# Start-up: the first v load is split, and the first attention load is ordered behind part of it

A Trainium2 kernel in Tile, reviewed for correctness before it was run.

## The reference

~~~python
import numpy as np
def setup_inputs():
    batch, n_heads, seq, head_dim = 8, 12, 1024, 64
    return {
        "attn_weights": np.random.randn(batch, n_heads, seq, seq).astype(np.float32),
        "v": np.random.randn(batch, n_heads, seq, head_dim).astype(np.float32),
    }
def reference(attn_weights: np.ndarray, v: np.ndarray) -> np.ndarray:
    return np.einsum('bhqs,bhsd->bhqd', attn_weights, v).astype(np.float32)
import numpy as _np_drawn
_drawn = setup_inputs
def setup_inputs():
    _np_drawn.random.seed(5946337)
    return _drawn()
~~~

## The kernel before

This version passed the check below.

~~~python
from contextlib import ExitStack
import concourse.bass as bass
import concourse.tile as tile
from concourse import bass_utils, mybir
from concourse.bass import ds, ts
from concourse._compat import with_exitstack
@with_exitstack
def kernel_body(
    ctx: ExitStack,
    tc: tile.TileContext,
    attn_weights: bass.AP,
    v: bass.AP,
    out: bass.AP,
):
    nc = tc.nc
    fp32 = mybir.dt.float32
    bf16 = mybir.dt.bfloat16
    PE, DVE, ACT = (getattr(mybir.EngineType, x) for x in ("PE", "DVE", "Activation"))
    B, H, Q, S = attn_weights.shape
    D = v.shape[-1]
    NH = B * H
    P = 128
    VH = 4
    VP = P // VH
    G = Q // VP // 2
    GH = G // 2
    HP = P // 2
    KW = S // (2 * P)
    SB = S // P
    VB = S // VP // SB
    NV = NH // VH
    NU = 2 * NV
    BURST = 8
    HELD_FROM = NV - 8
    BY_SYNC = NV - 4
    RING = 5
    NO = 2 * RING
    HALVED = (0, NU - 2, NU - 1)
    def slot(q):
        return q % NO
    attn_q = attn_weights.rearrange("b (hq four) (p r) s -> (b hq) (four p) (r s)", four=VH, p=VP)
    out_q = out.rearrange("b (hq four) (p r) d -> (b hq) (four p) (r d)", four=VH, p=VP)
    out_2 = out.rearrange("b h q d -> (b h) q d").rearrange(
        "(hq two four) (p r) d -> hq (four p) two (r d)", two=2, four=VH, p=VP
    )
    v_2 = v.rearrange("b h q d -> (b h) q d").rearrange(
        "(hq two four) (p r) d -> hq (four p) two (r d)", two=2, four=VH, p=VP
    )
    def on_dve(g):
        return g % 8 in (0, 2, 4, 5, 7)
    def count_of(g):
        return sum(on_dve(x) == on_dve(g) for x in range(g + 1))
    PER_DVE = sum(on_dve(g) for g in range(G))
    PER_ACT = G - PER_DVE
    with tc.tile_critical(no_gpsimd_drain=True):
        sem = tc.alloc_semaphore
        sb = lambda name, shape, dt: nc.alloc_sbuf_tensor(name, shape, dt).ap()
        ident = sb("ident", [P, P], fp32)
        spread = sb("spread", [P, VB, P], bf16)
        abf = [sb(f"abf{i}", [P, G, S], bf16) for i in range(2)]
        at = sb("at", [P, G, KW, P, 2], bf16)
        vr = sb("vr", [P, 2, VB, SB * D], bf16)
        vbf = sb("vbf", [P, SB, VH, D], bf16)
        ot = sb("ot", [P, GH, P], fp32)
        osb = sb("osb", [P, NO, 2 * G, D], fp32)
        v32 = osb[:, ds(NO - 2, 2)].rearrange("p n r d -> p (n r d)")
        bank = [nc.alloc_psum_tensor(f"bank{i}", [P, 512], fp32).ap() for i in range(8)]
        pt = [b.rearrange("p (k j) -> p k j", k=KW) for b in bank[:4]]
        po = bank[4:6]
        px = bank[6:8]
        s_abf = [sem(f"s_abf{i}") for i in range(2)]
        s_second = {n: sem(f"s_second{n}") for n in HALVED}
        s_v0, s_v = sem("s_v0"), sem("s_v")
        s_osb, s_held, s_end = sem("s_osb"), sem("s_held"), sem("s_end")
        s_t = {True: sem("s_t_dve"), False: sem("s_t_act")}
        s_sp = [sem("s_sp_dve"), sem("s_sp_act")]
        s_m = [sem("s_m_dve"), sem("s_m_act")]
        s_back = sem("s_back")
        s_cp = [sem(f"s_cp{g}") for g in range(G - 4)]
        s_last = [sem("s_last_dve"), sem("s_last_act")]
        s_ot = [sem(f"s_ot{h}") for h in range(2)]
        s_vbf = [sem(f"s_vbf{h}") for h in range(2)]
        s_out, s_fin = sem("s_out"), [sem("s_fin0"), sem("s_fin1")]
        s_memset, s_const, s_vr = sem("s_memset"), sem("s_const"), sem("s_vr")
        s_half, s_free = sem("s_half"), sem("s_free")
        pe = nc.tensor
        def transpose_g(a, g, n):
            if g >= 4:
                pe.wait_ge(s_cp[g - 4], n)
            words = a[:, g].bitcast(fp32).rearrange("p (c k) -> p k c", k=KW)
            for k in range(KW):
                last = pe.matmul(
                    out=pt[g % 4][:, k],
                    lhsT=words[:, k],
                    rhs=ident,
                    is_transpose=True,
                    start=(k == 0),
                    stop=(k == KW - 1),
                )
            last.then_inc(s_t[on_dve(g)])
        def spread_v(two, banks):
            for h, ps in enumerate(banks):
                rows = ds(h * VP, VP)
                for b in range(VB):
                    last = pe.matmul(
                        out=ps,
                        lhsT=spread[rows, b],
                        rhs=vr[rows, two, b],
                        start=(b == 0),
                        stop=(b == VB - 1),
                    )
                last.then_inc(s_sp[h % 2])
        def transpose_back(parts=((0, 4, px[0]), (4, 4, px[1]))):
            for j0, jn, ps in parts:
                for j in range(jn):
                    last = pe.matmul(
                        out=ps[:, ds(j * P, P)],
                        lhsT=ot[:, j0 + j],
                        rhs=ident,
                        is_transpose=True,
                        start=(j == 0),
                        stop=(j == jn - 1),
                    )
                last.then_inc(s_back)
        def multiply(outs, h, half):
            n = 0
            for kw in range(KW):
                for par in range(2):
                    last = pe.matmul(
                        out=outs,
                        lhsT=vbf[:, 2 * kw + par, h],
                        rhs=at[:, ds(half * GH, GH), kw, ds(h * VP, VP), par],
                        start=(n == 0),
                        stop=(n == SB - 1),
                    )
                    n += 1
            return last
        def wait_both(s, n):
            for x in s:
                pe.wait_ge(x, n)
        def pe_unit(i, n, loaded, it):
            pe.wait_ge(*loaded)
            for g in range(G):
                if g == GH:
                    pe.wait_ge(s_half, n)
                transpose_g(abf[i], g, n)
            wait_both(s_ot, n)
            if i == 0:
                pe.wait_ge(s_vr, it)
                odd = pe.snap((it - 1) % 2)
                with pe.If(odd > 0):
                    spread_v(1, po + px)
                with pe.Else():
                    spread_v(0, po + px)
                wait_both(s_vbf, it * 2)
            transpose_back()
            wait_both(s_last, n)
            for hp in range(2):
                for h in range(2):
                    for half in range(2):
                        outs = po[hp][ds(half * D, D), ds(h * GH * VP, GH * VP)]
                        last = multiply(outs, 2 * hp + h, half)
                last.then_inc(s_m[hp])
        pe.wait_ge(s_const, 1 + VH)
        with nc.Fori(1, NV + 1, 1, engines=(PE,)) as it:
            loaded = pe.snap(it * 16)
            second = pe.snap(it * 2)
            first = pe.snap(second - 1)
            pe_unit(0, first, (s_abf[0], loaded), it)
            pe_unit(1, second, (s_abf[1], loaded), it)
        wait_both(s_ot, NU + 1)
        transpose_back()
        def engine(dve):
            eng = nc.vector if dve else nc.scalar
            copy = nc.vector.tensor_copy if dve else nc.scalar.copy
            per = PER_DVE if dve else PER_ACT
            e = 0 if dve else 1
            def spread_copy(h, ps, count):
                eng.wait_ge(s_sp[e], count)
                copy(
                    out=vbf[:, :, h], in_=ps.rearrange("p (k d) -> p k d", k=SB)
                ).then_inc(s_vbf[e])
            def back_copy(rows, j0, jn, ps, count):
                eng.wait_ge(s_back, count)
                return copy(
                    out=rows.rearrange("p (half j) d -> p j half d", half=2)[:, ds(j0, jn)],
                    in_=ps[:, ds(0, jn * P)].rearrange("p (j half d) -> p j half d", half=2, d=D),
                )
            def back_copies(rows, count, free=None):
                if free is not None:
                    eng.wait_ge(s_free, free)
                for k in range(2):
                    last = back_copy(rows, 4 * k, 4, px[k], count + k + 1)
                last.then_inc(s_out)
            def copy_g(g, count):
                eng.wait_ge(s_t[dve], count)
                ins = copy(
                    out=at[:, g].rearrange("c k j two -> c (k j two)"),
                    in_=bank[g % 4].bitcast(bf16),
                )
                if g < G - 4:
                    ins.then_inc(s_cp[g])
                elif g == (G - 1 if dve else G - 2):
                    ins.then_inc(s_last[e])
            def product(count):
                eng.wait_ge(s_m[e], count)
                copy(
                    out=ot.rearrange("c j (h p) -> c h j p", h=VH)[:, ds(2 * e, 2)],
                    in_=po[e].rearrange("c (h j p) -> c h j p", h=2, j=GH),
                ).then_inc(s_ot[e])
            mine = [g for g in range(G) if on_dve(g) == dve]
            def unit(n, base, rows, free):
                of_t, of_sp, of_back, of_m = base
                for g in mine:
                    copy_g(g, of_t + (n * per + count_of(g)))
                if n % 2 == 0:
                    spread_copy(e, po[e], of_sp + (n + 1))
                    spread_copy(2 + e, px[e], of_sp + (n + 2))
                if not dve:
                    back_copies(rows, of_back + 2 * n, free)
                product(of_m + (n + 1))
            un = 2 if dve else 4
            with nc.Fori(1, 2 * NV // un + 1, 1, engines=(DVE if dve else ACT,)) as it:
                base = [eng.snap(it * (un * k) - un * k) for k in (per, 1, 2, 1)]
                if not dve:
                    free = eng.snap(it + 0)
                    this = eng.snap((it - 1) % RING * 2)
                    last = eng.snap((it + (RING - 2)) % RING * 2)
                for n in range(un):
                    rows = None
                    if not dve:
                        at_slot = last + 1 if n == 0 else this + (n - 1) // 2
                        rows = osb[:, ds(at_slot, 1), ds((n - 1) % 2 * G, G)].rearrange(
                            "p one r d -> p (one r) d"
                        )
                    unit(n, base, rows, free if n == 1 and not dve else None)
            k = 1 - e
            rows = osb[:, slot(NV - 1), ds(G, G)]
            back_copy(rows, 4 * k, 4, px[k], 2 * NU + k + 1).then_inc(s_fin[k])
        nc.vector.memset(ident, 0.0).then_inc(s_memset)
        nc.vector.memset(spread, 0.0).then_inc(s_memset)
        for h in range(2):
            nc.vector.memset(ot[:, :, ds(h * HP, HP)], 0.0).then_inc(s_ot[h])
        nc.vector.wait_ge(s_v0, 16 * 4)
        nc.vector.tensor_copy(out=vr.rearrange("p two b x -> p (two b x)"), in_=v32).then_inc(s_vr, 2)
        engine(True)
        engine(False)
        pool = nc.gpsimd
        def load_attn(n):
            pieces = [(0, GH), (GH, GH)] if n in HALVED else [(0, G)]
            for g0, gn in pieces:
                pool.dma_start(
                    out=abf[n % 2][:, ds(g0, gn)].rearrange("p g s -> p (g s)"),
                    in_=attn_q[n // 2][:, ds((n % 2 * G + g0) * S, gn * S)],
                ).then_inc(s_abf[n % 2] if g0 == 0 else s_second[n], 16)
        def load_v(iv):
            pool.dma_start(
                out=vr.rearrange("p two b x -> p two (b x)"), in_=v_2[iv]
            ).then_inc(s_v, 16)
        def store(q, fours, eng, done):
            eng.wait_ge(s_out, 2 * (q + fours) + 1)
            at_slot = osb[:, ds(slot(q), fours)].rearrange("p n r d -> p n (r d)")
            eng.dma_start(
                out=out_2[q // 2] if fours == 2 else out_q[q],
                in_=at_slot if fours == 2 else at_slot[:, 0],
                **({"single_packet": True} if eng is pool else {}),
            ).then_inc(done, 16)
        load_attn(0)
        load_attn(1)
        pool.wait_ge(s_memset, 2)
        pool.affine_select(
            out=ident,
            in_=ident,
            compare_op=mybir.AluOpType.not_equal,
            fill=1.0,
            base=0,
            pattern=[[-1, P]],
            channel_multiplier=1,
        ).then_inc(s_const)
        for h in range(VH):
            pool.wait_ge(s_const, h + 1)
            pool.affine_select(
                out=spread[ds(h * VP, VP)],
                in_=spread[ds(h * VP, VP)],
                compare_op=mybir.AluOpType.not_equal,
                fill=1.0,
                base=0,
                pattern=[[1, VB], [-1, P]],
                channel_multiplier=VB,
            ).then_inc(s_const)
        for n in range(NU - 2):
            q, i = n // 2, n % 2
            if i == 0 and q % 2 == 1 and q + 1 < NV:
                for s in s_sp:
                    pool.wait_ge(s, 2 * q + 2)
                load_v((q + 1) // 2)
            pool.wait_ge(s_t[True], (n + 1) * PER_DVE)
            load_attn(n + 2)
            if i == 0 and q % BURST == 0 and 0 < q <= HELD_FROM:
                for k in range(q - BURST, q, 2):
                    store(k, 2, pool, s_osb)
            if i == 1 and q % BURST == 1 and 1 < q:
                pool.wait_ge(s_osb, 16 * (q // 2))
                pool.sem_inc(s_free, BURST // 2)
        for q in range(HELD_FROM, BY_SYNC, 2):
            store(q, 2, pool, s_held)
        pool.drain()
        v32_2 = v32.rearrange("p (two x) -> p two x", two=2)
        for two, p0, pn in ((0, 0, P), (1, 0, 96), (1, 96, 22), (1, 118, 10)):
            nc.sync.dma_start(
                out=v32_2[ds(p0, pn), two], in_=v_2[0][ds(p0, pn), two]
            ).then_inc(s_v0, 16)
        nc.sync.sem_inc(s_free, RING)
        def relay(to, of, n, by=1):
            nc.sync.wait_ge(of, n)
            nc.sync.sem_inc(to, by)
        relay(s_half, s_second[0], 16)
        relay(s_half, s_abf[1], 16)
        with nc.Fori(1, NV // 2, 1, engines=(mybir.EngineType.SP,)) as it:
            four, eight = (nc.sync.snap(it * x) for x in (32, 16))
            for n in range(4):
                relay(s_half, s_abf[n % 2], four + 16 * (n // 2))
                if n == 2:
                    relay(s_vr, s_v, eight, 2)
        for n in HALVED[1:]:
            relay(s_half, s_second[n], 16)
        store(NV - 4, 2, nc.sync, s_end)
        store(NV - 2, 1, nc.sync, s_end)
        rows = osb[:, slot(NV - 1)].rearrange("p (u half j) d -> p u half j d", u=2, half=2)
        outs = out_q[NV - 1].rearrange("p (u half j d) -> p u half j d", u=2, half=2, j=GH)
        nc.sync.wait_ge(s_out, NU)
        nc.sync.dma_start(out=outs[:, 0], in_=rows[:, 0]).then_inc(s_end, 16)
        for k in range(2):
            nc.sync.wait_ge(s_fin[k], 1)
            js = ds(4 * k, 4)
            nc.sync.dma_start(out=outs[:, 1, :, js], in_=rows[:, 1, :, js]).then_inc(s_end, 16)
        nc.sync.wait_ge(s_osb, 16 * (HELD_FROM // 2))
        nc.sync.wait_ge(s_held, 16 * (BY_SYNC - HELD_FROM) // 2)
        nc.sync.wait_ge(s_end, 16 * 5)
_INS = ['attn_weights', 'v']
_OUTS = [((8, 12, 1024, 64), 'float32')]
def kernel(**inputs):
    import numpy as _np
    import concourse.bacc as _bacc
    import concourse.tile as _tile
    from concourse import mybir as _mybir
    from concourse.bass_utils import run_bass_kernel_spmd as _run
    nc = _bacc.Bacc("TRN2", target_bir_lowering=False, num_devices=1)
    arrays, args = {}, []
    for name in _INS:
        a = _np.ascontiguousarray(inputs[name])
        if a.dtype.kind in "iu":
            a = a.astype(_np.int64)
        arrays[f"in_{name}_dram"] = a
        args.append(nc.dram_tensor(f"in_{name}_dram", a.shape, _mybir.dt.from_np(a.dtype), kind="ExternalInput").ap())
    for i, (shape, dtype) in enumerate(_OUTS):
        dt = _mybir.dt.from_np(_np.dtype(dtype))
        args.append(nc.dram_tensor(f"out_{i}_dram", shape, dt, kind="ExternalOutput").ap())
    with _tile.TileContext(nc) as tc:
        kernel_body(tc, *args)
    r = _run(nc, [arrays], core_ids=[0])
    got = tuple(r.results[0][f"out_{i}_dram"] for i in range(len(_OUTS)))
    return got[0]
~~~

## The change

The kernel computes attention weights times v for 96 heads, four heads at a time, with attention rows cast to bf16 by DMAs from the Pool queue and the first v tiles brought in by the sync queue. The change gives the head of the first v load precedence over the large attention loads. The first 64 partitions of v's first half become their own DMA on a new semaphore `s_v0_ahead`, and Pool waits for it before `load_attn(0)`. DVE waits for this piece and for the four remaining pieces before it casts v into `vr`.

~~~diff
--- before.py
+++ after.py
@@ -69,9 +69,9 @@
         po = bank[4:6]
         px = bank[6:8]
         s_abf = [sem(f"s_abf{i}") for i in range(2)]
         s_second = {n: sem(f"s_second{n}") for n in HALVED}
-        s_v0, s_v = sem("s_v0"), sem("s_v")
+        s_v0_ahead, s_v0, s_v = sem("s_v0_ahead"), sem("s_v0"), sem("s_v")
         s_osb, s_held, s_end = sem("s_osb"), sem("s_held"), sem("s_end")
         s_t = {True: sem("s_t_dve"), False: sem("s_t_act")}
         s_sp = [sem("s_sp_dve"), sem("s_sp_act")]
         s_m = [sem("s_m_dve"), sem("s_m_act")]
@@ -240,8 +240,9 @@
         nc.vector.memset(ident, 0.0).then_inc(s_memset)
         nc.vector.memset(spread, 0.0).then_inc(s_memset)
         for h in range(2):
             nc.vector.memset(ot[:, :, ds(h * HP, HP)], 0.0).then_inc(s_ot[h])
+        nc.vector.wait_ge(s_v0_ahead, 16)
         nc.vector.wait_ge(s_v0, 16 * 4)
         nc.vector.tensor_copy(out=vr.rearrange("p two b x -> p (two b x)"), in_=v32).then_inc(s_vr, 2)
         engine(True)
         engine(False)
@@ -264,8 +265,9 @@
                 out=out_2[q // 2] if fours == 2 else out_q[q],
                 in_=at_slot if fours == 2 else at_slot[:, 0],
                 **({"single_packet": True} if eng is pool else {}),
             ).then_inc(done, 16)
+        pool.wait_ge(s_v0_ahead, 16)
         load_attn(0)
         load_attn(1)
         pool.wait_ge(s_memset, 2)
         pool.affine_select(
@@ -305,12 +307,12 @@
         for q in range(HELD_FROM, BY_SYNC, 2):
             store(q, 2, pool, s_held)
         pool.drain()
         v32_2 = v32.rearrange("p (two x) -> p two x", two=2)
-        for two, p0, pn in ((0, 0, P), (1, 0, 96), (1, 96, 22), (1, 118, 10)):
+        for two, p0, pn in ((0, 0, HP), (0, HP, HP), (1, 0, 96), (1, 96, 22), (1, 118, 10)):
             nc.sync.dma_start(
                 out=v32_2[ds(p0, pn), two], in_=v_2[0][ds(p0, pn), two]
-            ).then_inc(s_v0, 16)
+            ).then_inc(s_v0 if two or p0 else s_v0_ahead, 16)
         nc.sync.sem_inc(s_free, RING)
         def relay(to, of, n, by=1):
             nc.sync.wait_ge(of, n)
             nc.sync.sem_inc(to, by)
~~~

## The check

The check is the build for the chip, then a run in the instruction-level simulator with its race detector on. The run must end, and the outputs must be finite and agree with the reference within bounds. The ways it can end:

A. it passes
B. a data race: two accesses to the same memory (SBUF, PSUM or DRAM) that nothing orders, a PSUM bank conflict among them
C. a semaphore race: a wait that different increments can meet, or an increment or clear that is not ordered with a wait and can change what the wait sees
D. deadlock or hang: instructions wait on each other for ever, whether the build finds the cycle, the simulator stops, or the run times out
E. NaN or inf turns up in an output or on the way
F. wrong values: finite, but they differ from the reference by more than the check allows
G. a read of memory that was never written or still holds another tile's data, or an access out of bounds
H. the build refuses the kernel: no space, an operand or instruction that the hardware rules do not allow, or a check of the builder such as low-precision accumulation
I. the chip stops the program with an error

## The review, before the run

**Semaphore counts, by hand.** The list is now `(0, 0, HP), (0, HP, HP), (1, 0, 96), (1, 96, 22), (1, 118, 10)`. The choice `s_v0 if two or p0 else s_v0_ahead` sends only the first entry to `s_v0_ahead`. Entry two has `p0 = 64`, and the last three have `two = 1`, so all four go to `s_v0`.

The totals are therefore 16 on `s_v0_ahead` and 64 on `s_v0`. The waits are `wait_ge(s_v0_ahead, 16)` on Pool and DVE, and `wait_ge(s_v0, 16 * 4)` on DVE. Each wait asks for the whole total of its semaphore, so no partial mix of DMAs can satisfy it. That matters because, per the Trainium skill page "DMA: Bandwidth & Descriptors", an intermediate count does not tell which bytes have landed. Neither semaphore is used in a loop or cleared.

**Deadlock at the start.** Pool's first instruction now blocks on SP. In SP's own stream the five v DMAs come first, with no wait before them. The `pool.drain()` written above them belongs to Pool, and the Fori blocks written earlier name PE, DVE or ACT only. The first DMA needs only DRAM `v` and untouched `osb`, so it completes unaided.

DVE's memsets precede its new wait and depend on nothing. Pool then issues `load_attn(0)` and `load_attn(1)`, and goes on to `s_memset`. SP's later relays on `s_second[0]` and `s_abf[1]` come after all five v DMAs. No cycle exists.

**Coverage of `v32`.** Half 0 is partitions 0–63 and 64–127. Half 1 is 0–95, 96–117 and 118–127. Every partition of both 2048-element halves is written once, with no overlap. The DVE cast into `vr` reads nothing unwritten.

**Cast against its writers.** DVE waits on both semaphores in program order before `tensor_copy(out=vr..., in_=v32)`. Omitting the `s_v0_ahead` wait would have been a race on 64 partitions; the line is there.

**Reuse of `osb` slots 8 and 9.** `v32` is the last two slots of `osb`. In ACT's first trip, `last = (1 + 3) % 5 * 2 = 8`, so unit 0 writes slot 9 very early. That write waits on `s_back`. PE's `transpose_back` follows `pe.wait_ge(s_vr, it)`, and `s_vr` is raised by the cast. The write therefore follows the read, and transitively all five DMAs. This chain is unchanged.

**Other semaphores whose timing shifts.**
- `s_vr`: DVE's increment of 2 precedes the first SP relay. That relay needs `load_v`, which waits for `s_sp` at 4, and PE's second spread needs `s_vr >= 2`.
- `s_free`: SP adds 5, then Pool adds 4 at q = 9 and at q = 17, making 13. ACT needs at most 12. Pool's additions follow stores that already needed SP's 5.
- `s_const`: Pool still gives 1 + 4, and PE waits for 5. It merely comes later.
- `s_abf`, `s_second`, `s_half`: the same DMAs and relays in the same order.

**PSUM.** No matmul or evacuation changes. The spread into `po + px` and the back transposes keep the same waits, so a later start cannot remove an ordering.

**Build matters.** `HP = 64` is defined above its use. The new slices are of the form the old 96-partition slice already used, and the fp32 to fp32 load stays legal on the sync queue. One more semaphore brings the kernel's explicit ones to roughly 45 of the 256 on the core, of which some are reserved. Consecutive waits already occur elsewhere, as in `wait_both`. The Pool wait before a cast DMA matches the loop's `s_t` wait before `load_attn(n + 2)`.

**Numerics.** The values and the order of accumulation are the same as before.

**Least trusted place.** The routing condition and the matching literal `16 * 4` deserve the least trust, since five DMAs now share two semaphores. The count 16 + 64 agrees with the waits. The cost is only a later start for the attention stream.

Chances: A 95%, B 1%, C 1%, D 1%, E 0.3%, F 0.4%, G 0.3%, H 0.8%, I 0.2%.

Forecast: A.

## The result

The version passed the check.

## An earlier try

An earlier version of this change failed with a semaphore race:

~~~text
SemaphoreRace: Pool (I-702) waits for semaphore $105 s_v0 >= 16, which can be met by SP (I-877) (incremented it to 16) and also by SP (I-881) (incremented it to 80): on hardware the wait may pass after either.
~~~

From that version to this one:

~~~diff
--- before.py
+++ after.py
@@ -70,7 +70,7 @@
         px = bank[6:8]
         s_abf = [sem(f"s_abf{i}") for i in range(2)]
         s_second = {n: sem(f"s_second{n}") for n in HALVED}
-        s_v0, s_v = sem("s_v0"), sem("s_v")
+        s_v0_ahead, s_v0, s_v = sem("s_v0_ahead"), sem("s_v0"), sem("s_v")
         s_osb, s_held, s_end = sem("s_osb"), sem("s_held"), sem("s_end")
         s_t = {True: sem("s_t_dve"), False: sem("s_t_act")}
         s_sp = [sem("s_sp_dve"), sem("s_sp_act")]
@@ -241,7 +241,8 @@
         nc.vector.memset(spread, 0.0).then_inc(s_memset)
         for h in range(2):
             nc.vector.memset(ot[:, :, ds(h * HP, HP)], 0.0).then_inc(s_ot[h])
-        nc.vector.wait_ge(s_v0, 16 * 5)
+        nc.vector.wait_ge(s_v0_ahead, 16)
+        nc.vector.wait_ge(s_v0, 16 * 4)
         nc.vector.tensor_copy(out=vr.rearrange("p two b x -> p (two b x)"), in_=v32).then_inc(s_vr, 2)
         engine(True)
         engine(False)
@@ -265,7 +266,7 @@
                 in_=at_slot if fours == 2 else at_slot[:, 0],
                 **({"single_packet": True} if eng is pool else {}),
             ).then_inc(done, 16)
-        pool.wait_ge(s_v0, 16)
+        pool.wait_ge(s_v0_ahead, 16)
         load_attn(0)
         load_attn(1)
         pool.wait_ge(s_memset, 2)
@@ -310,7 +311,7 @@
         for two, p0, pn in ((0, 0, HP), (0, HP, HP), (1, 0, 96), (1, 96, 22), (1, 118, 10)):
             nc.sync.dma_start(
                 out=v32_2[ds(p0, pn), two], in_=v_2[0][ds(p0, pn), two]
-            ).then_inc(s_v0, 16)
+            ).then_inc(s_v0 if two or p0 else s_v0_ahead, 16)
         nc.sync.sem_inc(s_free, RING)
         def relay(to, of, n, by=1):
             nc.sync.wait_ge(of, n)
~~~

## Which parts matter

Each of these was run through the same check:

- the change without its part at lines 244 to 244 (from `nc.vector.wait_ge(s_v0, 16 * 4)`) of the kernel before: passed the check
- the change without its part at lines 309 to 312 (from `for two, p0, pn in ((0, 0, P), (1, 0, 96), (1, 96, 22), (1, 118, 10)):`) of the kernel before: deadlocked ("DeadlockException: Deadlock detected! / simulate(): machine quiescent with 6 timeline(s) still parked — deadlock: /   core 0 I-437: parked on SemWait { wait: SyncWait { sync_type: semaphore, id: 105, ant_name: Some("s_v0_ahead"), wait_mode: sem_ge_imm, wait_value: Some(16), wait_reg: None }, receive_overhead_ns: 11 }")

## Why

The change rests on one new semaphore, `s_v0_ahead`, with one increment and two waits. The run passed, and the earlier try and the runs with a part left out show which pieces carry weight.

**A count only one DMA can meet.** The earlier try kept all five v pieces on `s_v0` and had Pool do `pool.wait_ge(s_v0, 16)`. The detector refused that. The wait "can be met by SP (I-877) (incremented it to 16) and also by SP (I-881) (incremented it to 80)", and 80 is the total of five DMAs of 16.

A count of 16 on a shared counter does not name the first piece. By the rule on the Trainium skill page "DMA: Bandwidth & Descriptors", the 22-partition piece would use 11 engines, so five counts would be posted before any of its data lands. The passing version routes by `.then_inc(s_v0 if two or p0 else s_v0_ahead, 16)`. Only the entry `(0, 0, HP)` has both values zero, so 16 on `s_v0_ahead` means exactly that piece.

**The other four pieces.** `(0, HP, HP)` and the three with `two = 1` add 64 to `s_v0`, and DVE waits for `16 * 4`, the whole total. A condition that sent any of them to `s_v0_ahead` would leave `s_v0` short of 64, the total that DVE waits for (not run).

**Someone must raise the new semaphore.** In the text Pool's `pool.wait_ge(s_v0_ahead, 16)` comes before `load_attn(0)`. The v loop on SP is written further down, after `pool.drain()`. The order across engines is not the order of the text: SP's stream starts with the five DMAs and no wait, so it feeds Pool.

The run without the new loop shows that this increment is needed. With the old four pieces all on `s_v0`, nothing increments `s_v0_ahead`. The run ended with "machine quiescent with 6 timeline(s) still parked", one of them on `s_v0_ahead` at 16. Pool and DVE both wait on it; PE then has no `s_const` and no attention data.

**DVE's own wait on the first piece.** `nc.vector.wait_ge(s_v0_ahead, 16)` orders the cast of `v32` after partitions 0–63 of the first half. The run without that line also passed, so the check does not need it. No other semaphore is raised by the first piece.

What may cover it is the second piece. Both pieces span 64 partitions, so by the page's rule both would use 16 engines. The page says a semaphore write lands after every earlier write from the same SDMA engine. If so, the second piece's 16 counts would imply the first piece's data. The detector's own reason is not shown.

**Reuse of the staging bytes.** `v32` is slots 8 and 9 of `osb`. ACT's unit 0 in its first trip writes slot 9, but only after `s_back`. PE's `transpose_back` follows `pe.wait_ge(s_vr, it)`, which the cast raises. The change leaves this chain alone.

**Not settled.** No run leaves out Pool's wait alone. Nothing shown measures whether the reordered start is faster or slower.

## On a chip

The pass without DVE's wait on `s_v0_ahead` should not be taken as leave to drop that line on a chip: the Trainium skill page on DMA says completion is not FIFO per issuing engine, and the cover from the second piece rests on every engine that carries the first piece also carrying the second. With the line in place the waits on `s_v0_ahead` and `s_v0` each ask for the whole of what their DMAs add, and by that page an intermediate value does not tell which bytes have landed; nothing shown was run on a chip.

## The review in hindsight

The forecast was right. Two steps decided it: counting "16 on `s_v0_ahead` and 64 on `s_v0`" and seeing that "Each wait asks for the whole total of its semaphore", then noting that SP's five v DMAs stand first in its stream with no wait before them. The earlier try's semaphore race bears out the first point; the deadlock without the new loop shows that the kernel cannot run unless `s_v0_ahead` is raised.

There is one real flaw. The review says "Omitting the `s_v0_ahead` wait would have been a race on 64 partitions; the line is there." The run without that line passed. The step assumed that a DMA without a wait of its own is unordered with the cast. It did not ask what the later piece's completion already implies: `(0, HP, HP)` has 64 partitions like `(0, 0, HP)` and follows it on the same queue. The page on DMA, which the review cites, says a semaphore write lands after all earlier writes of its SDMA engine. Applying that rule to the two shapes would have made the claim "probably covered, keep the wait anyway" rather than a certain race.

## What to carry to other kernels

When a kernel begins to wait for one DMA out of several in flight that share a semaphore, give that DMA its own semaphore: a wait for a part of their shared total can be met by the wrong increments, and the detector refused exactly that. Then recount every wait on the old semaphore, and check that some increment of the new one exists in a stream that can reach it unaided. Keep an explicit wait for every DMA whose bytes are read: a simulator pass without one may rest on an ordering between DMAs that depends on their shapes.
